# A change to a kernel

A Trainium2 kernel in raw Bass. Each change is traced through the code before it is run; then its result is given, and at the end why.

## The inputs

From the reference program:

~~~python
D_MODEL = 1024
BATCH = 1
SEQ = 1024
DEPTH = 1
EXPAND = 2
D_INNER = EXPAND * D_MODEL
D_CONV = D_INNER // 2
D_RET = D_INNER - D_CONV
RET_HEADS = 4
RET_QK_DIM = 256
RET_V_DIM = D_RET // RET_HEADS
CONV_WIDTH = 31
CHUNK = 128
ROPE_BASE = 10000.0
NORM_EPS = 1e-6
N_IN = 3 * D_CONV + 2 * RET_HEADS * RET_QK_DIM + 2 * D_RET
_first_inputs = first_inputs
_narrow_inputs = first_inputs
CHUNK_2 = 64
D_MIX = D_MODEL
HEAD_DIM = 64
GROUP_W = D_MIX // 4
A_GROUPS = GROUP_W // HEAD_DIM
A_BLOCK = 128
B_HEADS = GROUP_W // HEAD_DIM
B_PREV_CHUNKS = 8
B_BAND = (B_PREV_CHUNKS + 1) * CHUNK_2
REL_CLIP = 128
C_HEADS = GROUP_W // HEAD_DIM
IDX_HEADS = 8
IDX_DIM = 64
TOPK_MAX = 256
Q_BLOCK = 128
T5_BUCKETS = 32
T5_MAX_DIST = 128
N_MEM = 256
M_HEADS = GROUP_W // HEAD_DIM
DEEPNORM_ALPHA = (2 * DEPTH) ** 0.25
DEEPNORM_BETA = (8 * DEPTH) ** -0.25
LN_EPS = 1e-5
D_IN = sum(SPLITS)
_first_inputs_2 = second_inputs
_narrow_inputs_2 = second_inputs
CHUNK_3 = 64
D_FF = 2816
def setup_inputs(seed=0):
    out = dict(first_inputs(seed))
    for name, value in second_inputs(seed + 1).items():
        if name != "x":
            out[name + "_2"] = value
    for name, value in third_inputs(seed + 2).items():
        if name != "x":
            out[name + "_3"] = value
    return out
def setup_inputs(seed=0):
    import zlib
    import numpy as np
    out = dict(_drawn_inputs(seed))
    spreads = {}
    factors = {}
    for name, (base, spread) in spreads.items():
        noise = np.random.default_rng([zlib.crc32(name.encode()), seed]).standard_normal(out[name].shape)
        drawn = base * np.exp(spread * noise) if base else spread * noise
        out[name] = __import__('jax').numpy.asarray(drawn.astype(out[name].dtype))
    for name, factor in factors.items():
        out[name] = (out[name] * factor).astype(out[name].dtype)
    return out
~~~

## The kernel

This version passes the check below. Parts that the changes do not touch are left out, as marked.

~~~python
from contextlib import ExitStack
import numpy as np
import concourse.bass as bass
from concourse import mybir
F32 = mybir.dt.float32
F32R = mybir.dt.float32r
I32 = mybir.dt.int32
ACT = mybir.ActivationFunctionType
ALU = mybir.AluOpType
AXX = mybir.AxisListType.X
P = 128
S = 1024
D = 1024
KT = D // P
TT = S // P
# ... lines 16 to 18 left out
HEADS = 4
RET_DK = 256
# ... lines 21 to 26 left out
FT = D_FF // P
LEVELS = 7
POOL_WINDOWS = (2, 4, 8, 16)
# ... lines 30 to 42 left out
class Count:
    def __init__(self, eng, sem):
        self.eng, self.sem, self.n = eng, sem, 0
    def then(self, ins):
        self.n += 1
        ins.then_inc(self.sem, 1)
        self.eng.wait_ge(self.sem, self.n)
# ... lines 50 to 56 left out
def build(nc, a, out):
    top = ExitStack()
    held = []
    def sem(name):
        held.append(nc.alloc_semaphore(name))
        return held[-1]
# ... lines 63 to 66 left out
    def at(kb, name, shape, dt=F32):
        size = 4 * int(np.prod(shape[1:]))
        assert kb * 1024 + size <= 206 * 1024, (name, kb, size)
        return nc.alloc_sbuf_tensor_at(name, shape, dt, offset=17 * 1024 + int(kb * 1024))
    with top:
        cols = at(0, "cols", [P, N_COLS])
        ident = at(2.5, "ident", [P, P])
# ... lines 74 to 79 left out
        pair = [top.enter_context(nc.psum_tensor(f"pair{i}", [P, 2, HALF], F32)) for i in range(4)]
# ... lines 81 to 115 left out
        with nc.Block() as block:
            @block.sync
            def _(sp):
                sp.dma_start(cols[:], a["cols"]).then_inc(consts_in, 16)
                sp.dma_start(ident[:], a["ident"]).then_inc(consts_in, 16)
# ... lines 121 to 127 left out
            def _(act):
# ... lines 129 to 139 left out
                nc.scalar.activation(rstd[:], ss[:], ACT.Sqrt, bias=eps6[:], scale=1.0 / D).then_inc(std_done, 1)
                act.wait_ge(diag_done, 1)
                for k in range(KT):
# ... lines 143 to 145 left out
                    nc.scalar.activation(u_raw[:, k % 2, :], flat(pair[(3 + k) % 4]), ACT.Identity,
                                         bias=msum[:, k:k + 1], scale=g1[:, k:k + 1]).then_inc(xt_free, 1)
# ... lines 148 to 235 left out
        def products(bank, w, x, k, n_k, first=True, last=True):
# ... lines 237 to 289 left out
        qk = nc.dram_tensor("qk", (2 * KT, P, S), F32, kind="Internal").ap()
# ... lines 291 to 322 left out
        with nc.Block() as block:
# ... lines 324 to 370 left out
            def _(act):
                def high_part(n):
# ... lines 373 to 375 left out
                    nc.scalar.activation(slot_view(w_parts[0], n), slot_view(wt, n), ACT.Copy).then_inc(job_hi, 1)
# ... lines 377 to 380 left out
                for n in range(N_JOBS):
# ... lines 382 to 388 left out
                    elif n < V0:
# ... lines 390 to 395 left out
                        nc.scalar.activation(qk_st[:, 2 * (i % 2) + s, :], flat(pair_of(n)), ACT.Copy,
                                             scale=1.0 if i < KT // 2 else RET_DK ** -0.5).then_inc(evac, 1)
                    elif n < G0:
                        m = n - V0
                        if m % KT == KT - 1:
                            for t in range(TT):
                                act.wait_ge(v_mm, m // KT * TT + t + 1)
                                nc.scalar.activation(v[:, t, m // KT * HALF:(m // KT + 1) * HALF],
                                                     pair[t // 2][:, t % 2, :], ACT.Copy).then_inc(evac, 1)
# ... lines 405 to 419 left out
            def _(dve):
# ... lines 421 to 423 left out
                def half_taps(count):
                    for i, j, n in taps[at_tap[0]:at_tap[0] + count]:
# ... lines 426 to 432 left out
                        if j == 0:
                            nc.vector.tensor_scalar(acc, x, w, cols[:, bcol + i:bcol + i + 1], ALU.mult,
                                                    ALU.add).then_inc(conv_step, 1)
                            continue
                        dst = acc if j < CONV_W - 1 else aT[:, i, PAD + lo:PAD + lo + HALF]
                        nc.vector.scalar_tensor_tensor(dst, x, w, acc, ALU.mult, ALU.add).then_inc(conv_step, 1)
                    at_tap[0] = min(at_tap[0] + count, len(taps))
                def rotate(i):
# ... lines 441 to 453 left out
                    nc.vector.tensor_tensor(x2, x2, rot1[:], ALU.add).then_inc(rot_step, 1)
# ... lines 455 to 472 left out
                        dve.wait_ge(trig_in, 32)
                    if GLU <= n < V0 and n % 2:
                        rotate((n - GLU) // 2)
                    if n:
                        half_taps(6 if is_row(n) else 13 if n % 2 == 0 or n >= G0 else 11 if n < GLU else 3)
                half_taps(len(taps))
# ... lines 479 to 485 stand in the diff
        ret_mask = at(195, "ret_mask", [P, HEADS, P])
        kd = at(197, "kd", [P, HEADS, RET_DK])
        onorm = at(201, "onorm", [P, HEADS, RET_DK])
        dec = at(205, "dec", [P, 2 * HEADS])
# ... lines 490 to 496 stand in the diff
                                                       sem("ot_ok"), sem("gated"))
# ... lines 498 to 605 stand in the diff
                        chain.mark(nc.vector.bn_stats(stat6[:, h, :], o))
                    chain.settle()
                    for h in range(HEADS):
                        chain.mark(nc.vector.bn_aggr(mv[:, h, :], stat6[:, h, :]))
                    chain.settle()
                    chain.then(nc.vector.tensor_tensor(rs[:, 3, :], mv[:, :, 1], dec[:, 0:HEADS], ALU.mult))
                    nc.vector.tensor_tensor(rs[:, 0, :], rs[:, 3, :], dec[:, 0:HEADS], ALU.mult).then_inc(var_ok, 1)
                    if c < TT - 1:
# ... lines 614 to 621 stand in the diff
                    if c:
                        dve.wait_ge(ot_mm, c)
                    for h in range(HEADS):
# ... lines 625 to 630 stand in the diff
                    pool.wait_ge(ot_ok, KT * (c + 1))
                    pool.wait_ge(gate_in, 16 * (c + 1))
                    y = yrT[:, :, c * P:(c + 1) * P]
                    nc.gpsimd.tensor_tensor(y, y, gate_c[:], ALU.mult).then_inc(gated, 1)
        cT = aT[:, :, PAD:]
        ycT = at(85, "ycT", [P, KT, S])
        sq = at(117, "sq", [P, 2, S])
        inv = at(125, "inv", [P, S])
# ... lines 639 to 648 left out
        with nc.Block() as block:
# ... lines 650 to 680 left out
            def _(act):
# ... lines 682 to 687 left out
                nc.scalar.activation(inv[:], flat(pair[3]), ACT.Sqrt, bias=eps6[:]).then_inc(std_ok, 1)
                for k in range(KT):
                    act.wait_ge(scaled_ok, k + 1)
                    nc.scalar.activation(cT[:, k, :], cT[:, k, :], ACT.Silu, bias=col("conv_ln_b", k),
                                         scale=col("conv_ln_g", k)).then_inc(act_ok, 1)
                    act.wait_ge(act_ok, k + 1)
                    nc.scalar.activation(c_hi[:, k, :], cT[:, k, :], ACT.Copy).then_inc(c_hi_ok, 1)
# ... lines 695 to 700 left out
            def _(dve):
# ... lines 702 to 706 left out
                nc.vector.reciprocal(inv[:], inv[:]).then_inc(inv_ok, 1)
                dve.wait_ge(inv_ok, 1)
                for k in range(KT + 1):
                    if k < KT:
                        dve.wait_ge(sq_ok, k + 1)
                        nc.vector.tensor_tensor(cT[:, k, :], cT[:, k, :], inv[:], ALU.mult).then_inc(scaled_ok, 1)
# ... lines 713 to 723 left out
        def project_out(tag, lhs, w_tile, w_order, w_loads, res_src, xt, tmp, small, g_bc, b_bc, g_src, b_src, dst,
# ... lines 725 to 730 left out
            norm_in, norm_sd, h_ok, tr_mm, tr_ok, h_out = (sem(tag + "_var"), sem(tag + "_sd"), sem(tag + "_h"),
# ... lines 732 to 735 left out
            st = small[:, 0:12]
# ... lines 737 to 740 left out
            with nc.Block() as block:
                @block.sync
                def _(sp):
# ... lines 744 to 749 left out
                    for t in range(TT):
# ... lines 751 to 753 left out
                        if t + ring < TT:
                            if hT is not None:
                                sp.wait_ge(tr_mm, t + 1)
# ... lines 757 to 759 left out
                def _(pe):
                    def transposes(t):
# ... lines 762 to 767 left out
                        last.then_inc(tr_mm, 1)
# ... lines 769 to 801 left out
                def evacuate(act, t):
                    act.wait_ge(tr_mm, t + 1)
                    nc.scalar.activation((hT[0] if parts else hT)[:, :, t * P:(t + 1) * P],
                                         flat(pair[2]).rearrange("p (k s) -> p k s", s=P), ACT.Copy).then_inc(tr_ok, 1)
                @block.scalar
                def _(act):
                    for i, (to, src) in enumerate(vecs):
                        act.dma_start(to[:], bcast(src, 0, D)).then_inc(vec_in, 16)
                    if split:
                        act.wait_ge(*early)
                        for n, k in enumerate(w_order):
# ... lines 813 to 815 left out
                            nc.scalar.activation(split["w"][0][:, k, :], w_tile(k), ACT.Copy).then_inc(part_hi, 1)
                            nc.scalar.activation(split["x"][0][:, k, :], split["raw"][:, k, :], ACT.Copy)\
                                .then_inc(part_hi, 1)
                    for t in range(TT):
                        if first_norm:
# ... lines 821 to 823 left out
                            nc.scalar.activation(sd, sq_, ACT.Sqrt, bias=eps6[:], scale=1.0 / D).then_inc(norm_sd, 1)
# ... lines 825 to 831 left out
                def _(dve):
# ... lines 833 to 848 left out
                    for t in range(TT):
# ... lines 850 to 853 left out
                        if first_norm:
# ... lines 855 to 857 left out
                            nc.vector.tensor_tensor(x_, x_, tmp[:], ALU.add).then_inc(res_ok, 1)
# ... lines 859 to 861 left out
                        else:
                            nc.vector.scalar_tensor_tensor(x_, x_, alpha, y_, ALU.mult, ALU.add).then_inc(res_ok, 1)
# ... lines 864 to 869 left out
                        nc.vector.bn_aggr(mv_, st).then_inc(norm_in, 1)
# ... lines 871 to 874 left out
                        nc.vector.scalar_tensor_tensor(x_, x_, rv, b_bc[:], ALU.mult, ALU.add).then_inc(h_ok, 1)
# ... lines 876 to 927 left out
        with nc.Block() as block:
# ... lines 929 to 1010 left out
            def _(act):
                def row_evacuation(step, n):
                    for t in range(TT):
                        j = step * TT + t
                        act.wait_ge(row_mm, j + 1)
                        nc.scalar.activation(row2[:, t, n * NR:(n + 1) * NR], pair[2 + j % 4 // 2][:, j % 2, 0:NR],
                                             ACT.Copy).then_inc(row_ok, 1)
                act.sem_inc(ix_out, 2)
                act.wait_ge(bq_ok, 1)
                for i in range(5):
                    o = chan("iq", i) if i < 4 else chan("ik")
                    act.wait_ge(ix_mm, i + 3)
                    nc.scalar.activation(chT[:, o, :], flat(pair[i % 2]), ACT.Identity, bias=col("b_in_2", o),
                                         scale=0.125 if i < 4 else 1.0).then_inc(ix_out, 1)
# ... lines 1025 to 1032 left out
                for m in range(2):
                    act.wait_ge(memT_mm, m + 1)
                    nc.scalar.activation(memT[:, :, m * P:(m + 1) * P],
                                         flat(pair[m]).rearrange("p (k s) -> p k s", s=P), ACT.Copy).then_inc(memT_ok, 1)
                for i in range(4):
                    act.wait_ge(kv_mm, i + 1)
                    nc.scalar.activation((kmT if i < 2 else vm)[:, i % 2, :], pair[2 + i // 2][:, i % 2, 0:MEM],
                                         ACT.Copy).then_inc(kv_ok, 1)
# ... lines 1041 to 1043 left out
                for name, count, func, scale in groups:
                    for i in range(count):
                        o = chan(name, i)
                        act.wait_ge(p2_mm, n + 3)
                        nc.scalar.activation(chT[:, o, :], flat(pair[n % 2]), func, bias=col("b_in_2", o),
                                             scale=scale).then_inc(p2_out, 1)
                        n += 1
            @block.vector
            def _(dve):
# ... lines 1053 to 1056 left out
                nc.vector.tensor_scalar(iws[:], row2[:, :, R2["iw"][0]:N_R2], float(8 ** -0.5), None,
                                        ALU.mult).then_inc(iws_ok, 1)
                dve.wait_ge(iws_ok, 1)
                for n, (t, g) in enumerate(logits):
# ... lines 1061 to 1066 left out
                    else:
                        dve.wait_ge(acc_ok, n)
                        nc.vector.scalar_tensor_tensor(sc, relu[:, n % 2, 0:w], iws[:, t, g:g + 1], sc, ALU.mult,
                                                       ALU.add).then_inc(acc_ok, 1)
# ... lines 1071 to 1105 left out
        with nc.Block() as block:
# ... lines 1107 to 1118 left out
            def _(dve):
# ... lines 1120 to 1134 left out
                chain.mark(nc.vector.reciprocal(rva, sda))
                chain.settle()
                for t in range(TT):
                    nc.vector.scalar_tensor_tensor(row2[:, t, 0:MEM], row2[:, t, 0:MEM], rva[:, t:t + 1], a_b_bc[:],
                                                   ALU.mult, ALU.add).then_inc(a_v_ok, 1)
                for c in range(2):
                    dve.wait_ge(a_mm, TT * (c + 1))
                    chain.then(nc.vector.tensor_tensor(mixedT[:, c, :], flat(pair[c]), chT[:, chan("a_u", c), :],
                                                       ALU.mult))
                    chain.then(nc.vector.tensor_tensor(mixedT[:, c, :], mixedT[:, c, :], chT[:, chan("a_g", c), :],
# ... lines 1145 to 1153 left out
                            o = pair[c][64 * i:64 * i + 64, t // 4, t % 4 * P:(t % 4 + 1) * P]
                            nc.tensor.matmul(o, ones_row[:, 0:64], a_row[:, g * P:(g + 1) * P], start=True, stop=False)
                            last = nc.tensor.matmul(o, row2[:, t, g * 64:(g + 1) * 64], wsT[:, g, :], start=False,
                                                    stop=True)
                        last.then_inc(a_mm, 1)
        bias_b = [at(200.75, "bias_b0", [P, 2, BAND]), at(45, "bias_b1", [P, 2, BAND])]
# ... lines 1160 to 1166 stand in the diff
            return lambda h: chT[64 * (h % 2):64 * (h % 2) + 64, chan(name, h // 2), :]
        def row_values(name):
            at0 = R2[name][0]
            return lambda kt, h: row2[:, kt, at0 + h * 64:at0 + (h + 1) * 64]
        s_x, pt_x = at(84, "s_x", [P, 4, BAND]), at(5, "pt_x", [P, 4, BAND])
        s_c, pt_c = at(100, "s_c", [P, 4, S]), at(164, "pt_c", [P, 4, S])
        group_m = {"q": chan("mq"), "gate": chan("mg"), "out": 6, "span": lambda t: (0, 2), "bias": None, "mask": None,
                   "keys": lambda h: kmT[64 * (h % 2):64 * (h % 2) + 64, h // 2, :],
                   "v": lambda kt, h: vm[:, kt, h * 64:(h + 1) * 64], "s": s_x, "pt": pt_x}
        group_b = {"q": chan("bq"), "gate": chan("bg"), "out": 2, "span": lambda t: (max(0, t - 4), min(t + 1, 5)),
                   "bias": lambda h, t, w: bias_b[h // 2][:, h % 2, BAND - w:BAND], "mask": lambda t: None,
                   "keys": chan_keys("bk"), "v": row_values("bv"), "s": s_x, "pt": pt_x}
        group_c = {"q": chan("cq"), "gate": chan("cg"), "out": 4, "span": lambda t: (0, t + 1),
                   "bias": lambda h, t, w: t5[:, h, S - w:S],
                   "mask": lambda t: choice[:, SC_AT[t]:SC_AT[t] + (t + 1) * P] if t >= 2 else None,
                   "keys": chan_keys("ck"), "v": row_values("cv"), "s": s_c, "pt": pt_c}
# ... lines 1183 to 1191 left out
                units += [(n, hh, k0, min(4, tiles - k0)) for k0 in range(0, tiles, 4)]
            last_unit.append(len(units))
        units_of = [[u for u in range(len(units)) if units[u][0] == n] for n in range(N_ITEMS)]
        t_bank = [pair[2][:, 0, :], pair[2][:, 1, :]]
        biased = [0]
        for n in range(N_ITEMS):
# ... lines 1198 to 1205 stand in the diff
        def rep_slot(m):
            return pair[3][:, m % 2, P:2 * P]
        with nc.Block() as block:
            @block.sync
            def _(sp):
                for i, b in enumerate(bias_b):
                    sp.dma_start(b[:], a["bias_b"][:, 2 * i:2 * i + 2, :]).then_inc(at_bias, 16)
                sp.dma_start(t5[:], a["bias_c"]).then_inc(at_c, 16)
                sp.wait_ge(mixed_ok, FIRST_C)
# ... lines 1215 to 1217 left out
            def _(pe):
                def scores(n):
                    g, t, p = items[n]
                    first, _ = g["span"](t)
                    if n:
                        if items[n - 1][0]["bias"]:
                            pe.wait_ge(drained, biased[n])
                        else:
                            pe.wait_ge(ex_ok, 2 * n)
                    for c0 in range(0, width(n), HALF):
                        w = min(HALF, width(n) - c0)
                        for hh in range(2):
                            r = 64 * hh
                            last = nc.tensor.matmul(pair[hh][:, c0 // HALF, 0:w],
                                                    chT[r:r + 64, g["q"] + p, t * P:(t + 1) * P],
                                                    g["keys"](2 * p + hh)[:, first * P + c0:first * P + c0 + w],
                                                    start=True, stop=True)
                            if c0 + w == width(n):
                                last.then_inc(sc_mm, 1)
                def transposes(n):
                    for u in units_of[n]:
                        _, hh, k0, count = units[u]
                        pe.wait_ge(ex_ok, 2 * n + hh + 1)
                        if u >= 2:
                            pe.wait_ge(pt_ok, u - 1)
                        for k in range(count):
                            last = nc.tensor.transpose(t_bank[u % 2][:, k * P:(k + 1) * P],
                                                       items[n][0]["s"][:, n % 2 * 2 + hh, (k0 + k) * P:(k0 + k + 1) * P],
                                                       ident[:])
                        last.then_inc(tr_mm, 1)
                def values(n):
                    g, t, p = items[n]
                    first, tiles = g["span"](t)
                    pe.wait_ge(pt_ok, last_unit[n])
                    if n >= 2:
                        pe.wait_ge(mixed_ok, n - 1)
                    for k in range(tiles):
                        for hh in range(2):
                            last = nc.tensor.matmul(o_slot(n)[64 * hh:64 * hh + 64, :], g["v"](first + k, 2 * p + hh),
                                                    g["pt"][:, n % 2 * 2 + hh, k * P:(k + 1) * P],
                                                    start=(k == 0), stop=(k == tiles - 1))
                    pe.wait_ge(rs_ok, n + 1)
                    nc.tensor.transpose(rep_slot(n), sums_rep[:, n % 2, :, :].rearrange("p h d -> p (h d)"),
                                        ident[:]).then_inc(pv_mm, 1)
                pe.wait_ge(corner_ok, 1)
                for n in range(N_ITEMS + 2):
                    if n < N_ITEMS:
                        scores(n)
# ... lines 1266 to 1270 left out
            def _(act):
                def exponent(n, hh):
# ... lines 1273 to 1275 left out
                    if g["bias"] is None and n >= 2:
                        act.wait_ge(tr_mm, last_unit[n - 2])
                    nc.scalar.activation(s_, s_ if g["bias"] else flat(pair[hh])[:, 0:width(n)], ACT.Exp,
                                         bias=nmax[:, n % 2 * 2 + hh:n % 2 * 2 + hh + 1],
                                         accum_out=sums[:, n % 4 * 2 + hh:n % 4 * 2 + hh + 1]).then_inc(ex_ok, 1)
                def copies(n, hh):
                    for u in units_of[n]:
# ... lines 1283 to 1285 left out
                        act.wait_ge(tr_mm, u + 1)
                        if n >= 2:
                            act.wait_ge(pv_mm, n - 1)
                        nc.scalar.activation(items[n][0]["pt"][:, n % 2 * 2 + hh, k0 * P:(k0 + count) * P],
                                             t_bank[u % 2][:, 0:count * P], ACT.Copy).then_inc(pt_ok, 1)
# ... lines 1291 to 1297 left out
            def _(dve):
                def maxima(n, hh):
                    g, t, p = items[n]
                    w, i = width(n), n % 2 * 2 + hh
                    s_, p_, m_ = g["s"][:, i, 0:w], flat(pair[hh])[:, 0:w], mx[:, i:i + 1]
                    dve.wait_ge(sc_mm, 2 * n + hh + 1)
# ... lines 1304 to 1307 left out
                    else:
                        if n >= 2:
                            dve.wait_ge(tr_mm, last_unit[n - 2])
                        bias, mask = g["bias"](2 * p + hh, t, w), g["mask"](t)
                        if mask is None:
                            nc.vector.tensor_tensor_reduce(out=s_, in0=p_, in1=bias, scale=1.0, scalar=LOWEST,
                                                           op0=ALU.add, op1=ALU.max, accum_out=m_).then_inc(maxed, 1)
                            dve.wait_ge(maxed, 2 * n + hh + 1)
                            dve.sem_inc(drained, 1)
                        else:
                            nc.vector.tensor_tensor(s_, p_, bias, ALU.add).then_inc(drained, 1)
                            dve.wait_ge(drained, biased[n] + hh + 1)
                            nc.vector.tensor_tensor_reduce(out=s_, in0=s_, in1=mask, scale=1.0, scalar=LOWEST,
                                                           op0=ALU.add, op1=ALU.max, accum_out=m_).then_inc(maxed, 1)
                    dve.wait_ge(maxed, 2 * n + hh + 1)
                    nc.vector.tensor_scalar(nmax[:, i:i + 1], m_, -1.0, None, ALU.mult).then_inc(sc_max, 1)
                def reciprocals(n):
                    dve.wait_ge(ex_ok, 2 * n + 2)
# ... lines 1326 to 1332 stand in the diff
                    tok = slice(t * P, (t + 1) * P)
                    dve.wait_ge(pv_mm, n + 1)
                    nc.vector.tensor_tensor(gated_rep[:, n % 2, :], rep_slot(n), chT[:, g["gate"] + p, tok],
                                            ALU.mult).then_inc(rep_ok, 1)
                    dve.wait_ge(rep_ok, n + 1)
                    nc.vector.tensor_tensor(mixedT[:, g["out"] + p, tok], o_slot(n), gated_rep[:, n % 2, :],
                                            ALU.mult).then_inc(mixed_ok, 1)
# ... lines 1340 to 1344 left out
                nc.vector.memset(t5[0:64, :, S - 64:S], NEG).then_inc(corner_ok, 1)
                dve.wait_ge(corner_ok, 1)
# ... lines 1347 to 1360 left out
        ALPHA = float(2.0 ** 0.25)
# ... lines 1362 to 1381 left out
        with nc.Block() as block:
# ... lines 1383 to 1402 left out
            def _(act):
                act.sem_inc(p3_out, 2)
                for t in range(TT):
                    act.wait_ge(i_mm, t + 1)
                    nc.scalar.activation(vi[:, t, :], pair[t // 2][:, t % 2, :], ACT.Copy).then_inc(i_out, 1)
                act.wait_ge(lb_dve, 4)
                nc.scalar.activation(lbs[:, 1:3, :], lbs[:, 1:3, :], ACT.Exp).then_inc(lb_act, 1)
                for n, func in ((0, ACT.Copy), (1, ACT.Silu), (2, ACT.Sigmoid), (3, ACT.Silu)):
# ... lines 1411 to 1416 left out
            def _(dve):
                own = Count(dve, lb_dve)
                lb0, lb1 = col("hgrn_lb")[:, 0:4], col("hgrn_lb")[:, 4:8]
                own.then(nc.vector.tensor_tensor(lbs[:, 0, :], lb0, lb1, ALU.max))
                own.then(nc.vector.tensor_tensor(lbs[:, 1, :], lb0, lbs[:, 0, :], ALU.subtract))
                own.then(nc.vector.tensor_tensor(lbs[:, 2, :], lb1, lbs[:, 0, :], ALU.subtract))
                own.then(nc.vector.memset(win[0][:, 0:16], 0.0))
                own.then(nc.vector.memset(win[1][:, 0:16], 0.0))
                dve.wait_ge(lb_act, 1)
                own.then(nc.vector.tensor_tensor(lbs[:, 3, :], lbs[:, 1, :], lbs[:, 2, :], ALU.add))
                own.then(nc.vector.reciprocal(lbs[:, 4, :], lbs[:, 3, :]))
                own.then(nc.vector.tensor_tensor(lbs[:, 5, :], lbs[:, 1, :], lbs[:, 4, :], ALU.mult))
                own.then(nc.vector.tensor_scalar(lbs[:, 6, :], lbs[:, 5, :], -1.0, 1.0, ALU.mult, ALU.add))
# ... lines 1430 to 1465 left out
        with nc.Block() as block:
# ... lines 1467 to 1482 left out
            def _(act):
# ... lines 1484 to 1487 left out
                for g in range(4):
                    act.wait_ge(pool_mm, g + 1)
                    nc.scalar.activation(y3T[:, g, :], flat(pair[g]), ACT.Copy, scale=col("pool_scale", g)).then_inc(pool_ok, 1)
# ... lines 1491 to 1497 left out
        with nc.Block() as block:
# ... lines 1499 to 1548 left out
            def _(act):
                def rows(n):
                    h, kind = items[n]
                    if kind == "end":
                        act.wait_ge(lv_mm, upto(n, has_mm))
                        nc.scalar.activation(kd_rows[:, h, :], flat(pair[n % 4]), ACT.Copy).then_inc(rows_ok, 1)
                for n in range(len(items) + 2):
                    if n < len(items):
                        h, kind = items[n]
                        e = dec_e[:, n % 2, :]
                        if has_diff(kind):
# ... lines 1560 to 1562 left out
                            nc.scalar.activation(e, e, ACT.Exp, scale=-1.0).then_inc(exp_ok, 1)
# ... lines 1564 to 1606 left out
        with nc.Block() as block:
# ... lines 1608 to 1642 left out
            def _(act):
                b = p3[:, FT3:FT3 + HEADS, :].rearrange("p h (c s) -> p h c s", s=P)
                nc.scalar.activation(elast[:], b[:, :, :, P - 1], ACT.Exp).then_inc(el_ok, 1)
                for c in range(TT):
# ... lines 1647 to 1654 left out
                    nc.scalar.activation(sd3, ms3, ACT.Sqrt, bias=eps6[:], scale=1.0 / P).then_inc(sd3_ok, 1)
            @block.vector
            def _(dve):
# ... lines 1658 to 1667 left out
                for c in range(TT):
                    if c < TT - 1:
                        dve.wait_ge(st3_mm, c + 1)
                        dve.wait_ge(o3_mm, c + 1)
                        for h in range(HEADS):
                            nc.vector.scalar_tensor_tensor(state3[:, h, :], state3[:, h, :], elast[:, h, c:c + 1],
                                                           pair[1][:, 0, h * P:(h + 1) * P], ALU.mult,
                                                           ALU.add).then_inc(st3_ok, 1)
# ... lines 1676 to 1703 left out
        with nc.Block() as block:
# ... lines 1705 to 1720 left out
            def _(act):
                w0, b0 = COL["conv_w_3"][0], COL["conv_b_3"][0]
                act.sem_inc(gelu_ok, 1)
                with act.Fori(0, FT // 2) as i:
                    for j in range(4):
                        act.wait_ge(up_mm, i * 4 + (j + 3))
                        act.wait_ge(g_ok, i * 2 + (j // 2 + 1))
                        nc.scalar.activation(ua[:, j, :], flat(pair[j]), ACT.Identity,
                                             bias=cols[:, bass.ds(i * 4 + (b0 + j), 1)],
                                             scale=cols[:, bass.ds(i * 4 + (w0 + 4 * FT + j), 1)]).then_inc(lin_ok, 1)
# ... lines 1731 to 1735 left out
            def _(dve):
# ... lines 1737 to 1739 left out
                with dve.Fori(0, FT // 2) as i:
                    for j in range(4):
                        dve.wait_ge(lin_ok, i * 4 + (j + 1))
                        nc.vector.scalar_tensor_tensor(ua[:, j, 1:], flat(pair[j])[:, 0:S - 1],
                                                       cols[:, bass.ds(i * 4 + (w0 + 2 * FT + j), 1)], ua[:, j, 1:],
                                                       ALU.mult, ALU.add).then_inc(cv_step, 1)
                        dve.wait_ge(cv_step, i * 4 + (j + 1))
                        nc.vector.scalar_tensor_tensor(ua[:, j, 2:], flat(pair[j])[:, 0:S - 2],
                                                       cols[:, bass.ds(i * 4 + (w0 + j), 1)], ua[:, j, 2:],
                                                       ALU.mult, ALU.add).then_inc(up_free, 1)
# ... lines 1750 to 1768 left out
        with nc.Block() as block:
# ... lines 1770 to 1789 left out
            def _(act):
                act.dma_start(lg_d[:], bcast(a["ln2_g"], 0, D)).then_inc(dn_vec, 16)
                act.dma_start(lb_d[:], bcast(a["ln2_b"], 0, D)).then_inc(dn_vec, 16)
                def high_parts(g, i):
                    for s in range(2):
                        act.wait_ge(dn_w[s], i * 16 + (g * FT // 2 + 1) * 16)
                        act.wait_ge(dn_used, i * 2 + (g * FT + s + 1))
                        nc.scalar.activation(dn_parts[0][:, s, :, :], wt[:, s, :, :], ACT.Copy).then_inc(dn_hi_ok, 1)
                        nc.scalar.activation(g_parts[0][:, s, :], gT[:, bass.ds(i * 2 + s, 1), g * HALF:(g + 1) * HALF]
                                             .rearrange("p o s -> p (o s)"), ACT.Copy).then_inc(dn_hi_ok, 1)
# ... lines 1800 to 1855 left out
            def _(dve):
                chain = Count(dve, dn_own)
                for g in range(2):
                    tiles = range(g * NG, (g + 1) * NG)
                    dve.wait_ge(xd_in[g], 16 * NG)
                    for t in tiles:
                        dve.wait_ge(dn_mm, t + 1)
                        nc.vector.scalar_tensor_tensor(xd[:, t, :], xd[:, t, :], ALPHA, flat(pair[t % NG]), ALU.mult,
                                                       ALU.add).then_inc(dn_res, 1)
# ... lines 1865 to 1898 left out
def shape_constants():
# ... lines 1900 to 1903 left out
    gamma = 1.0 - 2.0 ** (-5.0 - head)
    i = np.arange(P)
    mask = np.where(i[None, None, :] >= i[:, None, None], gamma[None, :, None] ** -(i[:, None, None] + 1.0), 0.0)
# ... lines 1907 to 1914 left out
    inv = np.stack([1.0 / np.minimum(np.arange(1, 17), w) for w in POOL_WINDOWS]).astype(f)
# ... lines 1916 to 1976 left out
~~~

## The check

Each version is built for the chip and then run in the instruction-level simulator with its race detector on. The run must end, and the outputs must be finite and agree with the reference within bounds. A version can fail by a data race, a semaphore race, a deadlock, NaN or inf, wrong values, a read of memory that it has not written, or a refusal by the build. The simulator fills memory that was never written with NaN and refuses most reads of bytes that still belong to an earlier tile.

## Change 1, to the kernel above

~~~diff
--- before.py
+++ after.py
@@ -479,7 +479,7 @@
                 dve.wait_ge(conv_step, len(taps))
                 dve.wait_ge(rot_step, 6 * KT)
         yrT = at(20, "yrT", [P, KT, S])
-        qk_c = at(85, "qk_c", [P, 2, 2 * KT, P])
+        qk_c = at(85, "qk_c", [P, 3, 2 * KT, P])
         gate_c = at(181, "gate_c", [P, KT, P])
         state = at(185, "state", [P, HEADS, 2, RET_DK])
         scT = at(193, "scT", [P, HEADS, P])
@@ -490,7 +490,7 @@
         stat6 = at(205.125, "stat6", [P, HEADS, 6])
         mv = at(205.25, "mv", [P, HEADS, 2])
         rs = at(205.375, "rs", [P, 4, HEADS])
-        qk_in = [sem(f"qk_in{s}") for s in range(2)]
+        qk_in = [sem(f"qk_in{s}") for s in range(3)]
         ret_in, gate_in, sc_mm, sc_ok = sem("ret_in"), sem("gate_in"), sem("sc_mm"), sem("sc_ok")
         kt_mm, kd_ok, o_mm, st_mm, st_ok = sem("kt_mm"), sem("kd_ok"), sem("o_mm"), sem("st_mm"), sem("st_ok")
         var_ok, rstd_ok, on_ok, ot_mm, ot_ok, gated = (sem("var_ok"), sem("rstd_ok"), sem("on_ok"), sem("ot_mm"),
@@ -498,108 +498,132 @@
         ret_dve = sem("ret_dve")
         pw_w = [sem(f"pw_w{s}") for s in range(2)]
         gamma = [1.0 - 2.0 ** (-5.0 - h) for h in range(HEADS)]
+        st_bank = [pair[1][:, 1, :], pair[3][:, 0, :], pair[3][:, 1, :]]
         with nc.Block() as block:
             @block.sync
             def _(sp):
-                sp.dma_start(qk_c[:, 0, :, :], qk[:, :, 0:P].rearrange("k p s -> p k s")).then_inc(qk_in[0], 16)
+                def chunk(c):
+                    sp.dma_start(qk_c[:, c % 3, :, :], qk[:, :, c * P:(c + 1) * P].rearrange("k p s -> p k s"))\
+                        .then_inc(qk_in[c % 3], 16)
+                chunk(0)
                 sp.dma_start(ret_mask[:], a["ret_mask"]).then_inc(ret_in, 16)
                 sp.dma_start(dec[:], a["qk_dec"]).then_inc(ret_in, 16)
+                chunk(1)
+                chunk(2)
                 for c in range(TT):
-                    if c >= 2:
-                        sp.wait_ge(o_mm, c - 1)
-                    if c:
-                        sp.dma_start(qk_c[:, c % 2, :, :], qk[:, :, c * P:(c + 1) * P].rearrange("k p s -> p k s"))\
-                            .then_inc(qk_in[c % 2], 16)
                     if c:
                         sp.wait_ge(gated, c)
                     sp.dma_start(gate_c[:], gates[KT:2 * KT, :, c * P:(c + 1) * P].rearrange("k p s -> p k s"))\
                         .then_inc(gate_in, 16)
+                    if c + 3 < TT:
+                        sp.wait_ge(o_mm, c + 1)
+                        chunk(c + 3)
                     if c == 1:
                         first_tiles(sp, a["conv_pw"], 0, pw_w)
             @block.tensor
             def _(pe):
+                def keys(c):
+                    pe.wait_ge(qk_in[c % 3], 16 * (c // 3 + 1))
+                    if c >= 2:
+                        pe.wait_ge(ot_ok, KT * (c - 1))
+                    for j in range(KT):
+                        last = nc.tensor.transpose(pair[0][:, j // 4, j % 4 * P:(j % 4 + 1) * P],
+                                                   qk_c[:, c % 3, KT + j, :], ident[:])
+                    last.then_inc(kt_mm, 1)
+                def scores(c):
+                    pe.wait_ge(qk_in[c % 3], 16 * (c // 3 + 1))
+                    if c:
+                        pe.wait_ge(sc_ok, c)
+                    for h in range(HEADS):
+                        for d in range(2):
+                            last = nc.tensor.matmul(pair[1][:, 0, h * P:(h + 1) * P], qk_c[:, c % 3, KT + 2 * h + d, :],
+                                                    qk_c[:, c % 3, 2 * h + d, :], start=(d == 0), stop=(d == 1))
+                    last.then_inc(sc_mm, 1)
+                def outputs(c):
+                    def o(h):
+                        return pair[2][:, h // 2, h % 2 * RET_DK:(h % 2 + 1) * RET_DK]
+                    for h in range(HEADS if c else 0):
+                        if h % 2 == 0:
+                            pe.wait_ge(on_ok, HEADS * (c - 1) + h + 2)
+                        pe.wait_ge(st_ok, HEADS * (c - 1) + h + 1)
+                        for d in range(2):
+                            nc.tensor.matmul(o(h), qk_c[:, c % 3, 2 * h + d, :], state[:, h, d, :], start=(d == 0 and h % 2 == 0),
+                                             stop=False)
+                    pe.wait_ge(sc_ok, c + 1)
+                    for h in range(HEADS):
+                        last = nc.tensor.matmul(o(h), scT[:, h, :], v[:, c, h * RET_DK:(h + 1) * RET_DK],
+                                                start=(c == 0 and h % 2 == 0), stop=(h % 2 == 1))
+                    last.then_inc(o_mm, 1)
+                def states(c):
+                    pe.wait_ge(kd_ok, HEADS * (c + 1))
+                    for h in range(HEADS):
+                        if HEADS * c + h >= 3:
+                            pe.wait_ge(st_ok, HEADS * c + h - 2)
+                        for d in range(2):
+                            last = nc.tensor.matmul(st_bank[(HEADS * c + h) % 3][:, d * RET_DK:(d + 1) * RET_DK],
+                                                    kd[:, h, d * P:(d + 1) * P], v[:, c, h * RET_DK:(h + 1) * RET_DK],
+                                                    start=True, stop=True)
+                        last.then_inc(st_mm, 1)
                 def transposes(c):
                     pe.wait_ge(on_ok, HEADS * (c + 1))
-                    if c:
+                    if c < TT - 1:
+                        pe.wait_ge(kd_ok, HEADS * (c + 2 if c + 2 < TT else TT - 1))
+                    else:
                         pe.wait_ge(ot_ok, KT * c)
                     for j in range(KT):
                         last = nc.tensor.transpose(pair[0][:, j // 4, j % 4 * P:(j % 4 + 1) * P],
                                                    onorm[:, j // 2, j % 2 * P:(j % 2 + 1) * P], ident[:])
                     last.then_inc(ot_mm, 1)
+                keys(0)
+                scores(0)
                 for c in range(TT):
-                    pe.wait_ge(qk_in[c % 2], 16 * (c // 2 + 1))
-                    if c:
-                        pe.wait_ge(st_ok, HEADS * c)
-                    for h in range(HEADS):
-                        for d in range(2):
-                            last = nc.tensor.matmul(pair[3][:, 0, h * P:(h + 1) * P], qk_c[:, c % 2, KT + 2 * h + d, :],
-                                                    qk_c[:, c % 2, 2 * h + d, :], start=(d == 0), stop=(d == 1))
-                    last.then_inc(sc_mm, 1)
-                    if c < TT - 1:
-                        if c:
-                            pe.wait_ge(kd_ok, HEADS * c)
-                        for j in range(KT):
-                            last = nc.tensor.transpose(pair[1][:, j // 4, j % 4 * P:(j % 4 + 1) * P],
-                                                       qk_c[:, c % 2, KT + j, :], ident[:])
-                        last.then_inc(kt_mm, 1)
+                    outputs(c)
                     if c:
                         transposes(c - 1)
-                    pe.wait_ge(sc_ok, c + 1)
-                    if c:
-                        pe.wait_ge(on_ok, HEADS * c)
-                    for h in range(HEADS):
-                        vc = v[:, c, h * RET_DK:(h + 1) * RET_DK]
-                        o = pair[2][:, h // 2, h % 2 * RET_DK:(h % 2 + 1) * RET_DK]
-                        last = nc.tensor.matmul(o, scT[:, h, :], vc, start=True, stop=(c == 0))
-                        if c:
-                            for d in range(2):
-                                last = nc.tensor.matmul(o, qk_c[:, c % 2, 2 * h + d, :], state[:, h, d, :],
-                                                        start=False, stop=(d == 1))
-                    last.then_inc(o_mm, 1)
                     if c < TT - 1:
-                        pe.wait_ge(kd_ok, HEADS * (c + 1))
-                        for h in range(HEADS):
-                            if h or c:
-                                pe.wait_ge(st_ok, HEADS * c + h)
-                            for d in range(2):
-                                last = nc.tensor.matmul(pair[3][:, 1, d * RET_DK:(d + 1) * RET_DK],
-                                                        kd[:, h, d * P:(d + 1) * P], v[:, c, h * RET_DK:(h + 1) * RET_DK],
-                                                        start=True, stop=True)
-                            last.then_inc(st_mm, 1)
+                        states(c)
+                        scores(c + 1)
+                        if c + 1 < TT - 1:
+                            keys(c + 1)
                 transposes(TT - 1)
             @block.scalar
             def _(act):
                 act.wait_ge(ret_in, 32)
-                def gains(c):
+                def gains(c, js):
                     act.wait_ge(ot_mm, c + 1)
-                    for j in range(KT):
+                    for j in js:
                         nc.scalar.activation(yrT[:, j, c * P:(c + 1) * P], pair[0][:, j // 4, j % 4 * P:(j % 4 + 1) * P],
                                              ACT.Identity, bias=col("ret_gn_b", j), scale=col("ret_gn_g", j))\
                             .then_inc(ot_ok, 1)
+                def decays(c):
+                    act.wait_ge(kt_mm, c + 1)
+                    for h in range(HEADS):
+                        nc.scalar.activation(kd[:, h, :], pair[0][:, h // 2, h % 2 * RET_DK:(h % 2 + 1) * RET_DK],
+                                             ACT.Copy, scale=dec[:, HEADS + h:HEADS + h + 1]).then_inc(kd_ok, 1)
+                decays(0)
                 for c in range(TT):
-                    if c < TT - 1:
-                        act.wait_ge(kt_mm, c + 1)
-                        if c:
-                            act.wait_ge(st_mm, HEADS * c)
-                        for h in range(HEADS):
-                            nc.scalar.activation(kd[:, h, :], pair[1][:, h // 2, h % 2 * RET_DK:(h % 2 + 1) * RET_DK],
-                                                 ACT.Copy, scale=dec[:, HEADS + h:HEADS + h + 1]).then_inc(kd_ok, 1)
                     if c:
-                        gains(c - 1)
+                        gains(c - 1, range(0, KT // 2))
                     act.wait_ge(var_ok, c + 1)
                     nc.scalar.activation(rs[:, 1, :], rs[:, 0, :], ACT.Sqrt, bias=eps6[:]).then_inc(rstd_ok, 1)
-                gains(TT - 1)
+                    if c:
+                        gains(c - 1, range(KT // 2, KT))
+                    if c + 1 < TT - 1:
+                        decays(c + 1)
+                gains(TT - 1, range(KT))
             @block.vector
             def _(dve):
                 chain = Count(dve, ret_dve)
-                dve.wait_ge(ret_in, 32)
-                chain.then(nc.vector.memset(state[:], 0.0))
-                for c in range(TT):
+                def mask(c):
                     dve.wait_ge(sc_mm, c + 1)
                     if c:
                         dve.wait_ge(o_mm, c)
-                    nc.vector.tensor_tensor(scT[:].rearrange("p h s -> p (h s)"), pair[3][:, 0, :],
+                    nc.vector.tensor_tensor(scT[:].rearrange("p h s -> p (h s)"), pair[1][:, 0, :],
                                             ret_mask[:].rearrange("p h s -> p (h s)"), ALU.mult).then_inc(sc_ok, 1)
+                dve.wait_ge(ret_in, 32)
+                chain.then(nc.vector.memset(state[:], 0.0))
+                mask(0)
+                for c in range(TT):
                     dve.wait_ge(o_mm, c + 1)
                     for h in range(HEADS):
                         o = pair[2][:, h // 2, h % 2 * RET_DK:(h % 2 + 1) * RET_DK]
@@ -614,8 +638,8 @@
                         for h in range(HEADS):
                             dve.wait_ge(st_mm, HEADS * c + h + 1)
                             st = state[:, h, :, :].rearrange("p d n -> p (d n)")
-                            nc.vector.scalar_tensor_tensor(st, st, float(gamma[h] ** P), pair[3][:, 1, :], ALU.mult,
-                                                           ALU.add).then_inc(st_ok, 1)
+                            nc.vector.scalar_tensor_tensor(st, st, float(gamma[h] ** P), st_bank[(HEADS * c + h) % 3],
+                                                           ALU.mult, ALU.add).then_inc(st_ok, 1)
                     dve.wait_ge(rstd_ok, c + 1)
                     chain.then(nc.vector.reciprocal(rs[:, 2, :], rs[:, 1, :]))
                     chain.then(nc.vector.tensor_tensor(rs[:, 2, :], rs[:, 2, :], dec[:, 0:HEADS], ALU.mult))
@@ -625,6 +649,8 @@
                         o = pair[2][:, h // 2, h % 2 * RET_DK:(h % 2 + 1) * RET_DK]
                         nc.vector.tensor_scalar(onorm[:, h, :], o, mv[:, h, 0:1], rs[:, 2, h:h + 1], ALU.subtract,
                                                 ALU.mult).then_inc(on_ok, 1)
+                    if c + 1 < TT:
+                        mask(c + 1)
             @block.gpsimd
             def _(pool):
                 for c in range(TT):
@@ -1160,7 +1186,7 @@
         t5 = at(148, "t5", [P, HEADS, S])
         w_o2 = at(116, "w_o2", [P, KT, D])
         small_x = at(94, "small_x", [P, 32])
-        nmax, sums, mx = small_x[:, 0:4], small_x[:, 4:12], small_x[:, 12:16]
+        nmax, sums, mx, rsum = small_x[:, 0:4], small_x[:, 4:12], small_x[:, 12:16], small_x[:, 16:24]
         sums_rep = at(95, "sums_rep", [P, 2, 2, 64])
         gated_rep = at(96, "gated_rep", [P, 2, P])
         def chan_keys(name):
@@ -1198,8 +1224,8 @@
             biased.append(biased[-1] + (2 if items[n][0]["bias"] else 0))
         at_bias, at_c, sc_mm, drained, maxed, sc_max, ex_ok = (sem("at_" + x) for x in (
             "bias", "t5", "sc", "drained", "maxed", "max", "exp"))
-        tr_mm, pt_ok, pv_mm, rs_ok, rep_ok, mixed_ok, corner_ok = (sem("at_" + x) for x in (
-            "tr", "pt", "pv", "rs", "rep", "mixed", "corner"))
+        tr_mm, pt_ok, pv_mm, inv_sums, rs_ok, rep_ok, mixed_ok, corner_ok = (sem("at_" + x) for x in (
+            "tr", "pt", "pv", "inv", "rs", "rep", "mixed", "corner"))
         wo2_early = sem("wo2_early")
         def o_slot(m):
             return pair[3][:, m % 2, 0:P]
@@ -1326,7 +1352,9 @@
                     if n >= 2:
                         dve.wait_ge(pv_mm, n - 1)
                     at0 = n % 4 * 2
-                    nc.vector.reciprocal(sums_rep[:, n % 2, :, :], sums[:, at0:at0 + 2].rearrange(
+                    nc.vector.reciprocal(rsum[:, at0:at0 + 2], sums[:, at0:at0 + 2]).then_inc(inv_sums, 1)
+                    dve.wait_ge(inv_sums, n + 1)
+                    nc.vector.tensor_copy(sums_rep[:, n % 2, :, :], rsum[:, at0:at0 + 2].rearrange(
                         "p (h o) -> p h o", o=1).broadcast_to([P, 2, 64])).then_inc(rs_ok, 1)
                 def mix(n):
                     g, t, p = items[n]
~~~

### Trace

1. Hunks in order.
 - `qk_c` goes from two to three slots at 85 KB.
 - `qk_in` goes from two to three semaphores.
 - The retention block is reordered. New `st_bank` = pair[1] bank 1 and pair[3] banks 0 and 1. Key transposes move from pair[1] to pair[0], shared with the `onorm` transposes. Scores move from pair[3] bank 0 to pair[1] bank 0. The sync and PE queues get new waits.
 - The DVE state update reads `st_bank[(HEADS * c + h) % 3]`, and `mask(c + 1)` runs at the end of each trip.
 - Attention: `rsum` = `small_x[:, 16:24]`, semaphore `inv_sums`, and the reciprocal is split into reciprocal and copy.

2. `qk_c` space. 3·16·128·4 = 24576 B, so 85 to 109 KB. `gate_c` starts at 181 KB and `yrT` ends at 52 KB. The placements of `v`, `aT` and the early `pw_w` tiles are left out, so 101 to 109 KB cannot be checked against them. Among printed tiles of this block nothing overlaps.

3. Slot reuse of `qk_c`. `chunk(0)`, `chunk(1)`, `chunk(2)` fill slots 0, 1, 2. `chunk(3)` into slot 0 follows `sp.wait_ge(o_mm, c + 1)` with c = 0. PE readers of slot 0 are `keys(0)`, `scores(0)`, `outputs(0)`, all at or before the matmul that raises `o_mm` to 1. The Trainium skill's TensorE page states that matmuls complete in program order. Trip c = 4 issues `chunk(7)` after o_mm ≥ 5; slot 1 last held chunk 4. Waits are 16·(c//3+1): 16, 32, 48, with one DMA in flight per semaphore. Closed.

4. Accumulation in `outputs`. Two heads share a bank. For c = 0, h = 0 has start and h = 1 has not. The start clears the whole bank's bits, so h = 1 overwrites columns 256 to 511. For c > 0, h = 0, d = 0 starts, and h = 1 finds clear bits, overwrites at d = 0 and adds at d = 1. The `scT` matmuls add with start=False. The values are right. Entry waits: h = 0 needs on_ok ≥ 4(c−1)+2, h = 2 needs 4(c−1)+4, which covers both heads of each bank. State reads wait st_ok ≥ 4(c−1)+h+1. Closed by those lines.

5. State banks. For n = 4c+h, PE waits st_ok ≥ n−2, meaning update n−3 has read the same bank. n = 3 waits for 1; n = 27 waits for 25. DVE waits st_mm ≥ n+1. It overwrites `state` only after `dve.wait_ge(o_mm, c + 1)`. Closed.

6. Scores and `scT`. `scores(c)` waits sc_ok ≥ c, so mask(c−1) has left pair[1] bank 0. `mask(c)` waits o_mm ≥ c before overwriting `scT`. Closed.

7. `kd` reuse. The removed wait was `act.wait_ge(st_mm, HEADS * c)`. `decays(c)` now waits only kt_mm ≥ c+1. On PE, `keys(c)` follows `states(c - 1)`, so by matmul completion order kt_mm = c+1 implies the reads of the old `kd` are finished. Closed.

8. Deadlock question. PE trip 0: `outputs(0)` needs sc_ok 1; `states(0)` needs kd_ok 4, then st_ok 1 at h = 3; `scores(1)`, `keys(1)`. ACT: decays(0), var_ok 1, decays(1) on kt_mm 2. DVE: stats, updates on st_mm 1 to 4, rstd_ok 1, onorm, mask(1). Trip 1: `transposes(0)` needs kd_ok 8, supplied by decays(1). `keys(2)` needs ot_ok 8; ACT's second half follows var_ok 2, which DVE raises before its state updates. At the end, `keys` and `decays` both run for 0 to 6. Nothing waits in a circle.

9. pair[0] is now shared by two producers. PE order on it is keys(0), keys(1), transposes(0), keys(2), transposes(1), and so on.
 - keys(1) after decays(0): `states(0)` waited kd_ok ≥ 4.
 - transposes(0) after decays(1): kd_ok ≥ 4·2 = 8.
 - keys(2) after gains(0): ot_ok ≥ 8.
 - Middle: transposes(3) waits kd_ok ≥ 20 for decays(4), and keys(4) before it waited ot_ok ≥ 24 for gains(2). keys(5) next waits ot_ok ≥ 32 for gains(3). Closed.

10. The tail of that sequence. Trip c = 5 issues keys(6), having waited ot_ok ≥ 40, i.e. gains(4). Trip 6 issues outputs(6), then transposes(5) with kd_ok ≥ 28, states(6), scores(7). `if c + 1 < TT - 1` is 7 < 7, so there is no keys(7). Trip 7 issues outputs(7) and transposes(6). The previous content of pair[0] is therefore transposes(5), read by gains(5), whose completion is ot_ok = 48. In transposes(6), `if c < TT - 1` is 6 < 7, true, so the wait is `kd_ok` ≥ HEADS·(TT−1) = 28, already met earlier. The `ot_ok` wait lies in the else branch, taken only for c = 7.

11. Does another chain order gains(5) before transposes(6)? PE waits on_ok ≥ 28, i.e. onorm(6) on DVE, which needs rstd_ok ≥ 7 and ot_mm ≥ 6. ACT trip 6 is `gains(c - 1, range(0, KT // 2))`, the Sqrt that raises rstd_ok to 7, then `gains(c - 1, range(KT // 2, KT))`. The first half (bank 0) precedes that Sqrt. The second half, j = 4 to 7 reading pair[0] bank 1, follows it. outputs(7) also waits sc_ok ≥ 8; mask(7) needs sc_mm 8 and o_mm 7, neither from ACT. `qk_in` for chunk 7 reaches back only to gated ≥ 4, ot_ok 32. kd_ok 28 comes from decays(6), before gains(5). So nothing orders ACT's four reads against PE's writes of j = 4 to 7. In time DVE's four onorm steps may let ACT finish first, but that is not an ordering. The PSUM page of the Trainium skill also makes a simultaneous PE write and ACT read in one bank and quadrant a collision.

12. transposes(7) takes the else branch, ot_ok ≥ 56 for gains(6). Closed.

13. Attention. `small_x` has 32 columns; 16 to 23 are free of `nmax`, `sums`, `mx`. The reciprocal writes `rsum`, `inv_sums` reaches n+1, one increment per item, and DVE waits n+1 before the broadcast copy. The copy writes `sums_rep` after pv_mm ≥ n−1. Reuse of an `rsum` slot comes four items later, behind pv_mm, which itself followed rs_ok. All operands are SBUF. Closed.

14. Weighing. The only fault found is the missing order between gains(5)'s second half and transposes(6) on pair[0] bank 1. It is absent on every schedule as an ordering, although the timing may happen to be harmless. The space beside `qk_c` is an unseen remainder. The forecast is a data race on pair[0] near the last chunk.

Verdict before the run: it fails with a data race (chance of passing: 6 in 100).

### Result

The version failed with a data race.

~~~text
PsumBankConflict: PSUM bank conflict (core 0): PE WRITE(pair0) and the earlier Activation READ(pair0) both use PSUM bank 1, partitions 0-31, and nothing orders them: the earlier instruction is Activation instruction #240 and engine PE is only synchronized with Activation instructions through #236.
Prior Instruction I-5614 : ACT Activation out=[dt.float32@yrT_5001_set+7808:[[8192, 128], [1, 128]]] in=[dt.float32@pair0_set+896:[[1024, 128], [1, 128]], dt.float32@cols_49_set+55:[[518, 128], [1, 1]], dt.float32@cols_49_set+47:[[518, 128], [1, 1]], 0] func=ActivationFunctionType.Identity  update:S[ot_ok]++1
Current Instruction I-5489 :  PE Matmult out=[dt.float32@pair0_set+512:[[1024, 128], [1, 128]]] in=[dt.float32@ident_50_set:[[128, 128], [1, 128]], dt.float32@onorm_5008_set+512:[[1024, 128], [1, 128]]] start_tensor_calc=True stop_tensor_calc=True is_transpose=True tile_size=(128, 128) tile_position=(0, 0) 
~~~

## Trying a fix

Steps 10 and 11 found this fault. Activation #240 is `gains(5)` at j = 7 (`yrT` +7808, `pair0` +896); the PE write is `transposes(6)` at j = 4 (`pair0` +512). #236 is then the trip 6 Sqrt, leaving four reads unordered.

~~~diff
--- before.py
+++ after.py
@@ -567,6 +567,6 @@
                 def transposes(c):
                     pe.wait_ge(on_ok, HEADS * (c + 1))
-                    if c < TT - 1:
-                        pe.wait_ge(kd_ok, HEADS * (c + 2 if c + 2 < TT else TT - 1))
+                    if c < TT - 2:
+                        pe.wait_ge(kd_ok, HEADS * (c + 2))
                     else:
                         pe.wait_ge(ot_ok, KT * c)
~~~

For c = 0 to 5 the wait keeps its values, 8 to 28. `transposes(6)` now takes the else branch and waits ot_ok ≥ 48, all of `gains(5)`. Those reads need only var_ok ≥ 7 and ot_mm ≥ 6, both raised without `transposes(6)`, so no circle forms. `transposes(7)` still waits for 56. What remains is a fault hidden in the later blocks, above all the attention split, which reads as ordered. Chance of passing: 92 in 100.

The patched version passed the check.

The pass confirms that the new else branch orders `transposes(6)` behind `gains(5)`; the patched version was not run on a chip. The patch cures the fault. Its wait stands before all eight transposes, so it also holds back j = 0 to 3, whose writes to bank 0 were already ordered behind the first half of `gains(5)`. Running both halves of `gains` before the Sqrt would also do, at the cost of the split.

## Why change 1 failed

The check requires PE and ACT accesses to one PSUM bank to be ordered. The Trainium skill's PSUM page says the chip does not arbitrate and a collision corrupts reads, so a chip is exposed too. Before the change, `transposes` waited `ot_ok` ≥ KT·c for every c above 0, and the key transposes had `pair[1]` to themselves. Whether timing would bring the two accesses together was not run.

The trace in hindsight. The forecast before the run was right. Steps 10 and 11 decided it: step 10 supplied the ineffective wait and the missing `keys(7)`, and step 11 saw that the second half of `gains(5)` "follows it", the Sqrt.

One detail of step 3 is false: `outputs(0)` does not read `qk_c`, because `for h in range(HEADS if c else 0):` runs no trip at c = 0. The readers of slot 0 for chunk 0 are `keys(0)` and `scores(0)`, both before the matmul that raises `o_mm` to 1, so its conclusion stands.

Step 2 rested on left-out placements. The patched version keeps the same `qk_c`, so the build and the simulator accept it there. Its pass likewise bears out the conclusions of steps 3 to 9 and 13 in the simulator only.

To carry over. When two producers alternate in one PSUM bank and each relies on the other's wait, check the tail trip where one stops: the next write must be ordered after the last read of that bank, by its own wait or through other waits. If that reader's loop was split around a signal, the signal covers only the first part.
